# Mixed sequence block: state-space scan, two attentions, convolution and gated feed-forwards

A Trainium2 kernel in raw Bass, and a series of changes to it. Each change is traced through the code, then its result is given.

The kernel runs a fixed list of matmul stages whose weights pass through two halves of `RAW`, `WH` and `WL`: ACT writes the rounded high part, DVE the remainder, and PE adds three products into PSUM. `steps` runs most stages as a `Fori` loop of two steps per turn, with peeled steps at head and tail, and `Step.val` (for `raw_in`, `Step.half`) gives each semaphore target as a function of the turn. The two-bank PSUM groups alternate, guarded by `slot_done` (PE has finished a slot) and `bank_free` (a group has been released). Each engine has its own block of instructions, and semaphores carry all ordering between them; ordering within Pool, ACT or DVE is carried by a `Chain` with `own.settle()`, or by a wait on a stage semaphore. Small helper buffers such as `TT` are reused at every step, so each reuse depends on a wait.

## The inputs

The reference program's inputs, by name, type and shape:

~~~text
x: float32 [1, 512, 1024]
c: float32 [1, 1024]
w_ada: float32 [1024, 3072]
b_ada: float32 [3072]
norm_w: float32 [1024]
w_in: float32 [1024, 8472]
conv_w: float32 [4, 1280]
conv_b: float32 [1280]
dt_bias: float32 [16]
a_log: float32 [16]
d_skip: float32 [16]
ssm_norm_w: float32 [1024]
b_f: float32 [8]
b_gate: float32 [2048]
w_proj_ssm: float32 [1024, 1024]
w_proj_att: float32 [1024, 1024]
w_out: float32 [1024, 1024]
final_norm_w: float32 [1024]
p_2: float32 [2, 1, 512, 256]
a_pw1_w_2: float32 [1, 1024, 2048]
a_pw1_b_2: float32 [1, 2048]
a_dw_w_2: float32 [1, 31, 1024]
a_dw_b_2: float32 [1, 1024]
a_ln_g_2: float32 [1, 1024]
a_ln_b_2: float32 [1, 1024]
a_pw2_w_2: float32 [1, 1024, 1024]
a_pw2_b_2: float32 [1, 1024]
b_wq_2: float32 [1, 1024, 1024]
kv_wk_2: float32 [1024, 1024]
kv_wv_2: float32 [1024, 1024]
b_wo_2: float32 [1, 1024, 1024]
ln_mix_g_2: float32 [2, 1024]
ln_mix_b_2: float32 [2, 1024]
ffn_w_up_2: float32 [2, 1024, 2816]
ffn_w_gate_2: float32 [2, 1024, 2816]
ffn_conv_w_2: float32 [2, 3, 2816]
ffn_conv_b_2: float32 [2, 2816]
ffn_w_down_2: float32 [2, 2816, 1024]
ple_w_gate_2: float32 [2, 1024, 1024]
ple_w_proj_2: float32 [2, 256, 1024]
ln_ffn_g_2: float32 [2, 1024]
ln_ffn_b_2: float32 [2, 1024]
~~~

## The kernel

This version passes the check below. Parts that the changes do not touch are left out, as marked.

~~~python
from contextlib import ExitStack
import numpy as np
import concourse.bass as bass
from concourse import mybir
F32 = mybir.dt.float32
F32R = mybir.dt.float32r
BF16 = mybir.dt.bfloat16
ACT = mybir.ActivationFunctionType
ALU = mybir.AluOpType
AX_X = mybir.AxisListType.X
P = 128
D = 1024
T = 512
KC = D // P
NT = T // P
SSM_HEADS, SSM_P, SSM_N, SSM_GROUPS = 16, 64, 64, 2
SSM_INNER = SSM_HEADS * SSM_P
HPG = SSM_HEADS // SSM_GROUPS
CONV_K = 4
XBC = SSM_INNER + 2 * SSM_GROUPS * SSM_N
XBC_C = XBC // P
FOX_HEADS = 8
SB_HEADS, SB_DIM = 16, 64
DW_K = 31
PAD = DW_K - 1
FFN = 2816
FC = FFN // P
FCONV_K = 3
PLE = 256
PC = PLE // P
LN_EPS, RMS_EPS = 1e-5, 1e-6
ALPHA = float((2.0 * 2) ** 0.25)
NEG = -1e30
HALF_ULP = 2.0 ** -24
Z0 = 0
XBC0 = Z0 + SSM_INNER
DT0 = XBC0 + XBC
Q0 = DT0 + SSM_HEADS
K0 = Q0 + D
V0 = K0 + D
ZA0 = V0 + D
FL0 = ZA0 + D
G0 = FL0 + FOX_HEADS
SMALL = 32 + FOX_HEADS
DOWN_S = 3
STAGES = [("xbc", XBC_C // 2), ("z", 4), ("ssm_out", 8), ("q", 4), ("k", 4), ("v", 4), ("za", 4), ("att_out", 8),
# ... lines 47 to 54 left out
NSLOTS = _g
COUNT = dict(STAGES)
# ... lines 57 to 64 left out
NPAR = _c
class Step:
    def __init__(self, first, turn=0):
        self.first, self.turn = first, turn
    def val(self, mul=1, add=0):
        return mul * self.first + add + 2 * mul * self.turn
    def half(self, mul=1, add=0):
        return (mul * self.first + add) // 2 + mul * self.turn
    def odd(self, mul=1, add=0):
        return (mul * self.first + add) % 2
class Chain:
    def __init__(self, eng, sem):
        self.eng, self.sem, self.base, self.k = eng, sem, 0, 0
    def did(self, ins):
        ins.then_inc(self.sem, 1)
        self.k += 1
    def settle(self):
        self.eng.wait_ge(self.sem, self.base + self.k)
def steps(eng, chain, n, per, body, head=0, tail=0):
    tail += (n - head - tail) % 2
    begin = chain.base + chain.k if chain else 0
    def one(s):
        if chain:
            chain.base, chain.k = begin + s.val(per), 0
        body(s)
        assert not chain or chain.k == per, (chain.k, per)
    for i in range(head):
        one(Step(i))
    turns = (n - head - tail) // 2
    if turns > 0:
        with eng.Fori(0, turns) as t:
            for i in range(2):
                one(Step(head + i, t))
    for i in range(n - tail, n):
        one(Step(i))
    if chain:
        chain.base, chain.k = begin + per * n, 0
def build(nc, w, w_ada, w_small, w_ple, p_t, x_t, par, out):
    with ExitStack() as ctx:
        KB = 1024
        base = (nc.sbuf_base + 31) // 32 * 32
        def at(name, kb, shape, dt=F32):
            return nc.alloc_sbuf_tensor_at(name, shape, dt, offset=base + int(kb * KB))
        def sem(name):
            return ctx.enter_context(nc.semaphore(name))
        X = at("X", 0, [P, KC, T])
        H = at("H", 16, [P, KC, T], F32R)
        L = at("L", 32, [P, KC, T], F32R)
        RAW = at("RAW", 48, [P, 2, 16, P])
        WH = at("WH", 64, [P, 2, 16, P], F32R)
        WL = at("WL", 80, [P, 2, 16, P], F32R)
        A = 96
        TT = at("TT", 188, [P, 4, T])
        CS = at("CS", 196, [P, T])
        MISC = 198
        ADA = [at(f"ADA{k}", A + 12 * k if k < 7 else 32, [P, 3 * D]) for k in range(KC)]
        ADAS = at("ADAS", 16, [P, 3 * D])
        XN = at("XN", A + 36, [P, KC, T])
        XC = at("XC", A + 0, [P, XBC_C, T])
        CE = at("CE", A + 20, [P, HPG, T])
        XD = at("XD", A + 36, [P, NT, SSM_INNER])
        XDD = at("XDD", A + 52, [P, NT, SSM_INNER])
        ST = at("ST", A + 68, [P, 3, T])
        BTOK = at("BTOK", A + 74, [P, NT, P])
        CBM = at("CBM", A + 76, [P, 2, T])
        MT = at("MT", A + 80, [P, 2, T])
        SM = at("SM", A + 84, [P, 4, T])
        ZS = at("ZS", A + 36, [P, KC, T])
        YH = at("YH", A + 68, [P, KC, T], F32R)
        YL = at("YL", A + 20, [P, KC, T], F32R)
        P1 = at("P1", A + 36, [P, KC, T])
        QK = at("QK", A + 52, [P, 2 * KC, T])
        VT = at("VT", A + 20, [P, KC, T])
        VTOK = at("VTOK", A + 0, [P, NT, D])
        PT = at("PT", A + 84, [P, NT, T])
        ZA = at("ZA", A + 0, [P, KC, T])
        MH = at("MH", A + 0, [P, KC, T], F32R)
        ML = at("ML", A + 52, [P, KC, T], F32R)
        SBC = sum(T - P * k for k in range(NT))
        EX = [at(f"EX{i}", A + 36 + 5 * i, [P, SBC]) for i in range(2)]
        AT = [at("AT0", A + 46, [P, SBC]), at("AT1", A + 84, [P, SBC])]
        HC = at("HC", A + 0, [P, KC, PAD + T])
        CV = at("CV", A + 20, [P, KC, T])
        FH = at("FH", A + 0, [P, FC, T], F32R)
        FL = at("FL", A + 44, [P, FC, T], F32R)
        PPL = at("PPL", A + 88, [P, PC, T], F32R)
        PWR = at("PWR", A + 36, [P, PC, D])
        WPH = at("WPH", A + 44, [P, PC, D], F32R)
        WPL = at("WPL", A + 52, [P, PC, D], F32R)
        PR = at("PR", A + 60, [P, PC, T])
        PPH = at("PPH", A + 64, [P, PC, T], F32R)
        PAR = at("PAR", MISC, [P, NPAR])
        o = MISC + NPAR * 4 / KB
        o = int(o * 32 + 1) / 32
        def small(name, shape, dt=F32):
            nonlocal o
            t = at(name, o, shape, dt)
            n = int(np.prod(shape[1:])) * (2 if dt == BF16 else 4)
            o += (n + 31) // 32 * 32 / KB
            return t
        IDENT = small("IDENT", [P, P])
        TRI = small("TRI", [P, P])
        IDB = small("IDB", [P, P], BF16)
        M_FOX = small("M_FOX", [P, P], BF16)
        M_SB = small("M_SB", [P, P], BF16)
        M_SSM = small("M_SSM", [P, P], BF16)
        ADAV = small("ADAV", [P, 3 * KC])
        GX = small("GX", [P, KC])
        CSIL = small("CSIL", [P, KC])
        COLS = small("COLS", [P, 6])
        MEANC, ONEC, NEGC, EPS_LN, EPS_RMS, SGN = (COLS[:, i:i + 1] for i in range(6))
        STAT = small("STAT", [P, 3, NT * FOX_HEADS])
        TOK = small("TOK", [P, 3, NT, SSM_HEADS])
        EL = small("EL", [P, HPG, NT])
        AEXP = small("AEXP", [P, 1])
        assert base + o * KB <= nc.sbuf_usable_end, (o, (nc.sbuf_usable_end - base) / KB)
        SWR = at("SWR", A + 84, [P, KC, SMALL])
        SWH = at("SWH", A + 86, [P, KC, SMALL], F32R)
        SWL = at("SWL", A + 88, [P, KC, SMALL], F32R)
        PS = ctx.enter_context(nc.psum_tensor("PS", [P, 8, T], F32))
        NB, MB = PS[:, 4, :], PS[:, 5, :]
        def col(name, i=0, n=1):
            return PAR[:, PCOL[name] + i:PCOL[name] + i + n]
        def dcol(name, i):
            if isinstance(i, int):
                return col(name, i)
            return PAR[:, bass.ds(i + PCOL[name], 1)]
        def rows(t, i, n):
            return t[:, i:i + n, :] if isinstance(i, int) else t[:, bass.ds(i, n), :]
# ... lines 194 to 230 left out
        LN_OF = {N_CONV: 0, N_MIX0: 1, N_OUT0: 2, N_MIX1: 3, N_OUT1: 4}
# ... lines 232 to 235 left out
        SB_OFF = {0: 0, 1: T, 3: T + 3 * P, 2: 2 * T}
        block = ctx.enter_context(nc.Block())
        @block.gpsimd
        def _(pool):
            own = Chain(pool, pool_own)
            own.did(nc.gpsimd.memset(IDENT[:], 0.0))
            own.did(nc.gpsimd.memset(IDB[:], 0.0))
            own.did(nc.gpsimd.memset(M_FOX[:], 0.0))
            own.did(nc.gpsimd.memset(M_SB[:], 0.0))
            own.did(nc.gpsimd.memset(M_SSM[:], 0.0))
            own.did(nc.gpsimd.memset(TRI[:], -1.0))
            for c, v in ((MEANC, 1.0 / D), (ONEC, 1.0), (NEGC, -1.0), (EPS_LN, LN_EPS), (EPS_RMS, RMS_EPS)):
                own.did(nc.gpsimd.memset(c, v))
            own.did(nc.gpsimd.memset(SGN[0:32], 1.0))
            own.settle()
            own.did(nc.gpsimd.memset(SGN[32:64], -1.0))
            own.settle()
            def select(t, op, fill, cm, step):
                nc.gpsimd.affine_select(out=t[:], in_=t[:], compare_op=op, fill=fill, base=0,
                                        pattern=[[step, P]], channel_multiplier=cm).then_inc(const_ready, 1)
            select(IDENT, ALU.not_equal, 1.0, 1, -1)
            select(IDB, ALU.not_equal, 1.0, 1, -1)
            select(M_FOX, ALU.is_ge, NEG, 1, -1)
            select(M_SB, ALU.is_gt, NEG, -1, 1)
# ... lines 260 to 281 left out
        def _(pe):
            own = None
            def product(ps, wh, wl, xh, xl, start, stop):
                nc.tensor.matmul(ps, wh, xh, start=start, stop=False)
                nc.tensor.matmul(ps, wh, xl, start=False, stop=False)
                return nc.tensor.matmul(ps, wl, xh, start=False, stop=stop)
            def slot(s, stage, units, ready=None, last=True, mul=1, part=0, ks=KC, group=None):
                g0 = SLOT0[stage] + part
                p = s.odd(mul, g0)
                b = s.odd(1, GROUP0[stage])
                pe.wait_ge(w_lo, s.val(mul, g0 + 1))
                if part == 0 and not (isinstance(s.val(), int) and s.val(1, GROUP0[stage]) < 2):
                    pe.wait_ge(bank_free, s.val(1, GROUP0[stage] - 1))
                for k in range(ks):
                    if ready:
                        pe.wait_ge(ready[0], ready[1] + ready[2] * (k + 1))
                    for u, (xh, xl) in enumerate(units):
                        i = u * KC + k
                        mm = product(PS[:, 2 * b + u, :], WH[:, p, i, :], WL[:, p, i, :], xh[:, part * KC + k, :],
                                     xl[:, part * KC + k, :], part == 0 and k == 0, last and k == ks - 1)
                mm.then_inc(slot_done, 1)
            def gemm(stage, units, ready=None):
                def one(s):
                    first = isinstance(s.val(), int) and s.val() == 0
                    slot(s, stage, units, ready if first else None)
                steps(pe, None, COUNT[stage], 0, one, head=2 if stage == "xbc" else 1 if ready else 0)
            hl, ylh = (H, L), (YH, YL)
            def norm(n):
                for m in range(KC):
                    pe.wait_ge(sq_ready, KC * n + m + 1)
                    nc.tensor.matmul(NB, MEANC.to_broadcast([P, P]), TT[:, m % 2, :], start=m == 0,
                                     stop=m == KC - 1).then_inc(sq_used, 1)
            def mean(n):
                pe.wait_ge(sum_ready, LN_OF[n] + 1)
                nc.tensor.matmul(MB, MEANC.to_broadcast([P, P]), TT[:, 2, :], start=True,
                                 stop=True).then_inc(mean_ready, 1)
            pe.wait_ge(const_ready, 6)
            norm(N_X)
# ... lines 320 to 328 left out
            def xt(i):
                c, half = divmod(i, 2)
                if i >= 2:
                    pe.wait_ge(xt_used, i - 1)
                for j in range(4):
                    mm = nc.tensor.transpose(PS[:, 6 + i % 2, j * P:(j + 1) * P],
                                             XC[:, 4 * half + j, c * P:(c + 1) * P], IDENT[:])
                mm.then_inc(xt_ps, 1)
            pe.wait_ge(xc_ready, COUNT["xbc"])
            xt(0)
            xt(1)
# ... lines 340 to 380 left out
            def seg(h):
                if h < 2:
                    pe.wait_ge(e_exp, HPG - 1 + h)
                else:
                    pe.wait_ge(seg_ready, h - 1)
                ps = PS[:, 6 + h % 2, :]
                nc.tensor.matmul(ps, IDENT[0:SSM_HEADS, h:h + 1].to_broadcast([SSM_HEADS, P]), CS[0:SSM_HEADS, :],
                                 start=True, stop=False)
                nc.tensor.matmul(ps, IDB[:], M_SSM[:].unsqueeze(1).to_broadcast([P, NT, P]), start=False,
                                 stop=True).then_inc(seg_ps, 1)
            def y(h):
                i, u = divmod(h, 2)
# ... lines 393 to 419 left out
            def v_tokens(n0, done):
                pe.wait_ge(bank_free, done)
                for m in range(KC):
                    if m >= 2:
                        pe.wait_ge(vtok_ready, n0 + m - 1)
                    for c in range(NT):
                        mm = nc.tensor.transpose(PS[:, 4 + m % 2, c * P:(c + 1) * P], VT[:, m, c * P:(c + 1) * P],
                                                 IDENT[:])
                    mm.then_inc(vt_ps, 1)
            v_tokens(0, GROUP0["v"] + COUNT["v"])
            def logits(i):
# ... lines 431 to 440 left out
                nc.tensor.matmul(ps[:, 0:n], IDENT[32:32 + FOX_HEADS, 32 + h:33 + h].to_broadcast([FOX_HEADS, P]),
                                 CS[32:32 + FOX_HEADS, 0:n], start=False, stop=True,
                                 skip_group_check=True).then_inc(lg_ready, 1)
            def turn(i):
                h, qb = divmod(i, NT)
                pe.wait_ge(pn_ready, i + 1)
                if i:
                    pe.wait_ge(pt_ready, i)
                for kc in range(qb + 1):
                    mm = nc.tensor.transpose(PS[:, 6, kc * P:(kc + 1) * P], TT[:, i % 2, kc * P:(kc + 1) * P], IDENT[:])
                mm.then_inc(tr_ready, 1)
            def values(h):
                pe.wait_ge(pt_ready, NT * (h + 1))
                if h:
                    pe.wait_ge(ot_ready, h)
                for kc in range(NT):
                    mm = nc.tensor.matmul(PS[:, 7, kc * P:T], VTOK[:, kc, h * P:(h + 1) * P], PT[:, kc, kc * P:T],
                                          start=kc == 0, stop=True, skip_group_check=True)
                mm.then_inc(pv_done, 1)
            n = NT * FOX_HEADS
            for i in range(n + 2):
                if i < n:
                    logits(i)
                if 1 <= i <= n:
                    turn(i - 1)
                if i >= 2 and (i - 2) % NT == NT - 1:
                    values((i - 2) // NT)
            gemm("za", (hl, hl))
            pe.wait_ge(ya_lo, COUNT["za"])
            gemm("att_out", (ylh, hl))
            pe.wait_ge(mg_lo, COUNT["att_out"])
            gemm("w_out", ((MH, ML), (MH, ML)))
            norm(N_FINAL)
            gemm("pw1", (hl, hl), (h_ready, KC * N_FINAL, 1))
            mean(N_CONV)
            norm(N_CONV)
            gemm("pw2", (ylh, ylh), (h_ready, KC * N_CONV, 1))
            def feed_forward(layer, n_mix, n_out):
                mean(n_mix)
                norm(n_mix)
                gate = f"gate{layer}"
                pe.wait_ge(ple_lo, layer + 1)
                for j in range(COUNT[gate]):
# ... lines 484 to 492 left out
                gemm(f"up{layer}", (hl, hl))
                pe.wait_ge(ff_lo, FC * (layer + 1))
                down = f"down{layer}"
                def one(s):
                    for part in range(DOWN_S):
                        slot(s, down, ((FH, FL), (FH, FL)), last=part == DOWN_S - 1, mul=DOWN_S, part=part,
                             ks=min(KC, FC - part * KC))
# ... lines 500 to 506 left out
            def zs(h):
# ... lines 508 to 514 left out
                for kc in (0, 1, 3, 2):
                    w = T - kc * P
                    reg = flat[:, SB_OFF[kc]:SB_OFF[kc] + w]
                    nc.tensor.matmul(reg, QK[r, KC + c, kc * P:(kc + 1) * P], QK[r, c, kc * P:T], start=kc != 3,
                                     stop=True, skip_group_check=True)
                    mm = nc.tensor.matmul(reg[:, 0:P], IDB[:], M_SB[:], start=False, stop=True, skip_group_check=True)
                mm.then_inc(sz_ps, 1)
            def tri(h):
                pe.wait_ge(sp_ready, h + 1)
                flat = PS[:, 4 * (h % 2):4 * (h % 2) + 3, :].rearrange("p b t -> p (b t)")
                ex = EX[h % 2]
                for kc in range(NT):
                    w = T - kc * P
                    mm = nc.tensor.matmul(flat[:, SB_OFF[kc]:SB_OFF[kc] + w], TRI[:], ex[:, SB_OFF[kc]:SB_OFF[kc] + w],
                                          start=False, stop=True, skip_group_check=True)
                    for jc in range(kc + 1, NT):
                        wj = T - jc * P
                        o = SB_OFF[kc] + (jc - kc) * P
                        mm = nc.tensor.matmul(flat[:, o:o + wj], NEGC.to_broadcast([P, P]),
                                              ex[:, SB_OFF[jc]:SB_OFF[jc] + wj], start=False, stop=True,
                                              skip_group_check=True)
                mm.then_inc(tri_done, 1)
            def sb_values(h):
                pb = (h % 2) * 64
                pe.wait_ge(a_ready, h + 1)
                if h >= 2:
                    pe.wait_ge(so_ready, h - 1)
                for kc in range(NT):
                    mm = nc.tensor.matmul(PS[pb:pb + 64, 4 * (h % 2) + 3, kc * P:T], VTOK[:, kc, h * 64:h * 64 + 64],
                                          AT[h % 2][:, SB_OFF[kc]:SB_OFF[kc] + T - kc * P], start=kc == 0,
                                          stop=True, skip_group_check=True)
                mm.then_inc(sb_pv, 1)
            for i in range(SB_HEADS + 2):
                if i < SB_HEADS:
                    zs(i)
                if 1 <= i <= SB_HEADS:
                    tri(i - 1)
                if i >= 2:
                    sb_values(i - 2)
            gemm("wo", (ylh, ylh), (so_lo, 0, 1))
            feed_forward(1, N_MIX1, N_OUT1)
        @block.scalar
        def _(act):
            own = Chain(act, act_own)
            a = nc.scalar.activation
            def split_hi(s, mul, g):
                if isinstance(s.val(), int) and s.val(mul, g) >= NSLOTS:
                    return
                p = s.odd(mul, g)
                act.wait_ge(raw_in[p], 16 * s.half(mul, g) + 16)
                if not (isinstance(s.val(), int) and s.val(mul, g) < 2):
                    act.wait_ge(slot_done, s.val(mul, g - 1))
                a(WH[:, p], RAW[:, p], ACT.Copy).then_inc(w_hi, 1)
            def slots(stage, body, per=0, tail=0, head=0):
                g0 = SLOT0[stage]
                def one(s):
                    split_hi(s, 1, g0 + 1)
                    body(s, s.odd(1, GROUP0[stage]))
                steps(act, own, COUNT[stage], per, one, tail=tail, head=head)
            def evacuated(s, stage):
                act.wait_ge(slot_done, s.val(1, SLOT0[stage] + 1))
            def squares(n, src, ready=None):
                for m in range(KC):
                    if ready:
                        act.wait_ge(ready[0], ready[1] + m + 1)
                    if KC * n + m >= 2:
                        act.wait_ge(sq_used, KC * n + m - 1)
                    a(TT[:, m % 2, :], src[:, m, :], ACT.Square).then_inc(sq_ready, 1)
                act.wait_ge(sq_used, KC * (n + 1))
                a(TT[:, 2, :], NB, ACT.Sqrt, bias=EPS_LN if n in LN_OF else EPS_RMS).then_inc(std_ready, 1)
            def norm_hi(n, dst, hi, bias=None, func=ACT.Identity):
                for m in range(KC):
                    act.wait_ge(t_ready, KC * n + m + 1)
                    if bias is None:
                        a(hi[:, m, :], dst[:, m, :], ACT.Copy).then_inc(hi_ready, 1)
                    else:
                        a(hi[:, m, :], dst[:, m, :], func, bias=bias(m))
                        a(dst[:, m, :], dst[:, m, :], func, bias=bias(m)).then_inc(hi_ready, 1)
# ... lines 593 to 600 left out
            act.wait_ge(const_ready, 6)
            squares(N_X, X)
            split_hi(Step(0), 1, 0)
            act.wait_ge(ada_ready, 1)
            norm_hi(N_X, XN, H, lambda m: ADAV[:, m:m + 1])
            def xbc(s, p):
                act.wait_ge(bank_free, s.val(1, GROUP0["xbc"] + 1))
                xc = rows(XC, s.val(2), 2)
                a(xc, xc, ACT.Silu).then_inc(xc_ready, 1)
            slots("xbc", xbc, head=2)
            act.wait_ge(dt_u, 2)
            a(SM[0:SMALL, 1, :], SM[0:SMALL, 1, :], ACT.Exp).then_inc(dt_e, 1)
            act.wait_ge(dt_w, 1)
            a(SM[0:SMALL, 3, :], SM[0:SMALL, 2, :], ACT.Ln).then_inc(dt_l, 1)
            act.wait_ge(bt_ps, 1)
            a(BTOK[:].rearrange("p c n -> p (c n)"), PS[:, 4, :], ACT.Copy).then_inc(bt_ready, 1)
            act.wait_ge(dt_x, 1)
            a(SM[0:SSM_HEADS, 1, :], SM[0:SSM_HEADS, 1, :], ACT.Exp).then_inc(dt_d, 1)
            act.wait_ge(cb_ps, 2)
# ... lines 620 to 628 left out
            def z(s, p):
                evacuated(s, "z")
                act.wait_ge(bank_free, s.val(1, GROUP0["z"]))
                a(rows(ZS, s.val(2), 2), PS[:, 2 * p:2 * p + 2, :], ACT.Silu).then_inc(bank_free, 1)
            act.wait_ge(y_ps, SSM_HEADS)
            slots("z", z)
            squares(N_SSM, XC, (yz_ready, 0))
            norm_hi(N_SSM, XC, YH)
            def gates(stage, bias0, name):
                def body(s, p):
                    evacuated(s, stage)
                    a(TT[:, p, :], PS[:, 2 * p + 1, :], ACT.Sigmoid,
                      bias=dcol(name, s.val(1, bias0))).then_inc(sig_ready, 1)
                return body
            slots("ssm_out", gates("ssm_out", 0, "b_gate"))
            def copies(stage, dst, m0, scale):
                def body(s, p):
                    evacuated(s, stage)
                    act.wait_ge(bank_free, s.val(1, GROUP0[stage]))
                    a(rows(dst, s.val(2, m0), 2), PS[:, 2 * p:2 * p + 2, :], ACT.Copy,
                      scale=scale).then_inc(bank_free, 1)
                slots(stage, body)
            copies("q", QK, 0, float(P ** -0.5))
            copies("k", QK, KC, 1.0)
            copies("v", VT, 0, 1.0)
            def p_turned(i):
                h, qb = divmod(i, NT)
                act.wait_ge(tr_ready, i + 1)
                if qb == 0 and h:
                    act.wait_ge(pv_done, h)
                a(PT[:, 0:qb + 1, qb * P:(qb + 1) * P],
                  PS[:, 6, 0:(qb + 1) * P].rearrange("p (k q) -> p k q", q=P), ACT.Copy).then_inc(pt_ready, 1)
            n = NT * FOX_HEADS
            for i in range(n + 1):
# ... lines 663 to 669 left out
                if i:
                    p_turned(i - 1)
            def za(s, p):
                evacuated(s, "za")
                act.wait_ge(bank_free, s.val(1, GROUP0["za"]))
                a(rows(ZA, s.val(2), 2), PS[:, 2 * p:2 * p + 2, :], ACT.Silu).then_inc(bank_free, 1)
                act.wait_ge(ya_ready, s.val(1, 1))
                a(rows(YH, s.val(2), 2), rows(QK, s.val(2), 2), ACT.Copy).then_inc(ya_hi, 1)
            slots("za", za)
            def att_out(s, p):
                gates("att_out", KC, "b_gate")(s, p)
                act.wait_ge(mg_ready, s.val(1, 1))
                a(rows(MH, s.val(), 1), rows(P1, s.val(), 1), ACT.Copy).then_inc(mg_hi, 1)
            slots("att_out", att_out)
            slots("w_out", lambda s, p: None)
            act.wait_ge(bank_free, GROUP0["w_out"] + COUNT["w_out"])
            squares(N_FINAL, X)
            norm_hi(N_FINAL, X, H)
            def load_ple(layer):
                act.dma_start(PWR[:], w_ple[layer]).then_inc(ple_in, 16)
                act.dma_start(PR[:], p_t[layer]).then_inc(ple_in, 16)
            def split_ple_hi(layer):
                act.wait_ge(ple_in, 32 * (layer + 1))
                a(WPH[:], PWR[:], ACT.Copy)
                a(PPH[:], PR[:], ACT.Copy).then_inc(ple_hi, 1)
            load_ple(0)
            slots("pw1", gates("pw1", KC, "pw1_b"))
            squares(N_CONV, CV, (cen_ready, KC * LN_OF[N_CONV]))
            norm_hi(N_CONV, CV, YH, lambda m: col("ln_b", m), ACT.Silu)
            split_ple_hi(0)
            slots("pw2", lambda s, p: None)
            def feed_forward(layer, n_mix, n_out):
                squares(n_mix, X, (cen_ready, KC * LN_OF[n_mix]))
                norm_hi(n_mix, X, H, lambda m: col("mix_b", KC * layer + m))
                gate = f"gate{layer}"
                def gate_body(s, p):
                    evacuated(s, gate)
                    act.wait_ge(bank_free, s.val(1, GROUP0[gate]))
                    a(TT[:, 0:2, :], PS[:, 2 * p:2 * p + 2, :], ACT.Sigmoid).then_inc(sig_ready, 1)
                slots(gate, gate_body)
                up = f"up{layer}"
                def up_body(s, p):
                    act.wait_ge(gc_ready, s.val(1, FC * layer + 1))
                    a(TT[:, p, :], TT[:, 3, :], ACT.Silu).then_inc(sl_ready, 1)
                    act.wait_ge(bank_free, s.val(1, GROUP0[up] + 1))
                    a(rows(FH, s.val(), 1), TT[:, 3:4, :], ACT.Copy).then_inc(ff_hi, 1)
                slots(up, up_body)
                down = f"down{layer}"
                def down_one(s):
                    for part in range(DOWN_S):
                        split_hi(s, DOWN_S, SLOT0[down] + part + 1)
# ... lines 721 to 727 left out
            for i in range(SB_HEADS + 1):
                if i < SB_HEADS:
# ... lines 730 to 737 left out
                    own.settle()
                    a(ex[:], ex[:], ACT.Ln, bias=1.0).then_inc(sz_exp, 1)
                if i:
                    h = i - 1
# ... lines 742 to 758 left out
        def _(dve):
# ... lines 760 to 762 left out
            def split_lo(s, mul, g):
                if isinstance(s.val(), int) and s.val(mul, g) >= NSLOTS:
                    return
                p = s.odd(mul, g)
                dve.wait_ge(w_hi, s.val(mul, g + 1))
                v.tensor_tensor(WL[:, p], RAW[:, p], WH[:, p].bitcast(F32), ALU.subtract).then_inc(w_lo, 1)
            def slots(stage, body, per=0, tail=0, head=0):
                g0 = SLOT0[stage]
                def one(s):
                    split_lo(s, 1, g0 + 1)
                    body(s, s.odd(1, GROUP0[stage]))
                steps(dve, own, COUNT[stage], per, one, tail=tail, head=head)
            def evacuated(s, stage, mul=1, more=0):
                dve.wait_ge(slot_done, s.val(mul, SLOT0[stage] + 1 + more))
            def free(s, stage, ins):
                ins.then_inc(bank_free, 1)
            def earlier_free(s, stage):
                dve.wait_ge(bank_free, s.val(1, GROUP0[stage]))
            def norm_out(n, src, dst, g, hi=None, lo=None):
                dve.wait_ge(std_ready, n + 1)
                own.did(v.reciprocal(acc, acc))
                own.settle()
                def low(m):
                    dve.wait_ge(hi_ready, KC * n + m + 1)
                    v.tensor_tensor(lo[:, m, :], dst[:, m, :], hi[:, m, :].bitcast(F32),
                                    ALU.subtract).then_inc(h_ready, 1)
# ... lines 789 to 795 left out
            def center(n, src):
                dve.wait_ge(mean_ready, LN_OF[n] + 1)
                for m in range(KC):
                    v.tensor_tensor(src[:, m, :], src[:, m, :], MB, ALU.subtract).then_inc(cen_ready, 1)
# ... lines 800 to 821 left out
            norm_out(N_X, X, XN, lambda m: GX[:, m:m + 1], H, L)
            def xbc(s, p):
                evacuated(s, "xbc")
                for tap in range(CONV_K):
# ... lines 826 to 843 left out
            R = slice(0, SMALL)
            U, E, W1, LN1 = (SM[R, i, :] for i in range(4))
            T0, T1, T2, T3 = (TT[R, i, :] for i in range(4))
            dve.wait_ge(dt_ps, 1)
            v.tensor_scalar(U, PS[R, 4, :], PAR[R, PCOL["small_b"]:PCOL["small_b"] + 1], SGN[R], ALU.add,
                            ALU.mult).then_inc(dt_u, 1)
            dve.wait_ge(dt_u, 1)
            v.scalar_tensor_tensor(E, U, -1.0, U, ALU.mult, ALU.min).then_inc(dt_u, 1)
            dve.wait_ge(dt_e, 1)
            v.tensor_scalar(W1, E, 1.0, None, ALU.add).then_inc(dt_w, 1)
            dve.wait_ge(dt_w, 1)
            own.did(v.tensor_scalar(T0, W1, -1.0, HALF_ULP, ALU.add, ALU.max))
            own.did(v.tensor_scalar(T1, W1, 1.0, None, ALU.is_equal))
            own.settle()
            own.did(v.reciprocal(T0, T0))
            own.did(v.tensor_tensor(T1, T1, E, ALU.mult))
            own.settle()
            own.did(v.tensor_tensor(T0, T0, E, ALU.mult))
            dve.wait_ge(dt_l, 1)
            own.settle()
            own.did(v.tensor_tensor(T0, T0, LN1, ALU.mult))
            own.settle()
            own.did(v.tensor_tensor(T0, T0, T1, ALU.add))
            own.settle()
            own.did(v.scalar_tensor_tensor(LN1, U, 0.0, T0, ALU.max, ALU.add))
            own.settle()
            S = slice(0, SSM_HEADS)
# ... lines 871 to 895 left out
                def scaled(dst, which):
                    return v.tensor_tensor(dst[:, c, fs].rearrange("p (h d) -> p h d", d=SSM_P), ps,
                                           TOK[:, which, c, hs].unsqueeze(2).to_broadcast([P, 8, SSM_P]), ALU.mult)
# ... lines 899 to 917 left out
            def seg(h):
                dve.wait_ge(seg_ps, h + 1)
                if h >= 2:
                    dve.wait_ge(y_ps, h - 1)
                v.tensor_tensor(MT[:, h % 2, :].rearrange("p (c t) -> p c t", c=NT),
                                PS[:, 6 + h % 2, :].rearrange("p (c t) -> p c t", c=NT),
                                TOK[:, 0, :, h:h + 1].to_broadcast([P, NT, P]), ALU.subtract).then_inc(seg_ready, 1)
# ... lines 925 to 941 left out
            slots("z", lambda s, p: None)
            dve.wait_ge(bank_free, GROUP0["z"] + COUNT["z"])
            for m in range(KC):
                v.tensor_tensor(XC[:, m, :], XC[:, m, :], ZS[:, m, :], ALU.mult).then_inc(yz_ready, 1)
            dve.wait_ge(yz_ready, KC)
            norm_out(N_SSM, XC, XC, lambda m: col("ssm_norm_w", m), YH, YL)
            def ssm_out(s, p):
                earlier_free(s, "ssm_out")
                dve.wait_ge(sig_ready, s.val(1, SIG0["ssm_out"] + 1))
                free(s, "ssm_out", v.tensor_tensor(rows(P1, s.val(), 1), PS[:, 2 * p:2 * p + 1, :], TT[:, p:p + 1, :],
                                                   ALU.mult))
# ... lines 953 to 955 left out
            def v_tokens(n0):
                for m in range(KC):
                    dve.wait_ge(vt_ps, n0 + m + 1)
                    v.tensor_copy(VTOK[:, :, m * P:(m + 1) * P],
                                  PS[:, 4 + m % 2, :].rearrange("p (c f) -> p c f", c=NT)).then_inc(vtok_ready, 1)
            v_tokens(0)
            n = NT * FOX_HEADS
            for i in range(n + 1):
                if i < n:
# ... lines 965 to 967 left out
                    own.settle()
                    v.tensor_scalar(STAT[:, 0, i:i + 1], STAT[:, 2, i:i + 1], -1.0, None, ALU.mult).then_inc(nm_ready, 1)
                if i:
                    j = i - 1
# ... lines 972 to 983 left out
            dve.wait_ge(ot_ready, FOX_HEADS)
            def za(s, p):
                dve.wait_ge(bank_free, s.val(1, GROUP0["za"] + 1))
                q = rows(QK, s.val(2), 2)
                v.tensor_tensor(q, q, rows(ZA, s.val(2), 2), ALU.mult).then_inc(ya_ready, 1)
                dve.wait_ge(ya_hi, s.val(1, 1))
                v.tensor_tensor(rows(YL, s.val(2), 2), q, rows(YH, s.val(2), 2).bitcast(F32),
                                ALU.subtract).then_inc(ya_lo, 1)
            slots("za", za)
            def att_out(s, p):
                earlier_free(s, "att_out")
                dve.wait_ge(sig_ready, s.val(1, SIG0["att_out"] + 1))
                ins = v.tensor_tensor(TT[:, p:p + 1, :], PS[:, 2 * p:2 * p + 1, :], TT[:, p:p + 1, :], ALU.mult)
                free(s, "att_out", ins)
                dve.wait_ge(bank_free, s.val(1, GROUP0["att_out"] + 1))
                p1 = rows(P1, s.val(), 1)
                v.tensor_tensor(p1, p1, TT[:, p:p + 1, :], ALU.add).then_inc(mg_ready, 1)
                dve.wait_ge(mg_hi, s.val(1, 1))
                v.tensor_tensor(rows(ML, s.val(), 1), p1, rows(MH, s.val(), 1).bitcast(F32),
                                ALU.subtract).then_inc(mg_lo, 1)
            slots("att_out", att_out)
            def w_out(s, p):
                evacuated(s, "w_out")
                for u in range(2):
                    x = rows(X, s.val(2, u), 1)
                    m = s.val(2, u + 2 * KC)
                    g = ADAV[:, m:m + 1] if isinstance(m, int) else ADAV[:, bass.ds(m, 1)]
                    ins = v.scalar_tensor_tensor(x, PS[:, 2 * p + u:2 * p + u + 1, :], g, x, ALU.mult, ALU.add)
                free(s, "w_out", ins)
# ... lines 1013 to 1015 left out
            def pw1(s, p):
                dve.wait_ge(sig_ready, s.val(1, SIG0["pw1"] + 1))
                free(s, "pw1", v.scalar_tensor_tensor(rows(HC, s.val(), 1)[:, :, PAD:PAD + T],
                                                      PS[:, 2 * p:2 * p + 1, :], dcol("pw1_b", s.val()),
                                                      TT[:, p:p + 1, :], ALU.add, ALU.mult))
                dve.wait_ge(bank_free, s.val(1, GROUP0["pw1"] + 1))
                cv, hc = rows(CV, s.val(), 1), rows(HC, s.val(), 1)
                for k in range(DW_K):
# ... lines 1024 to 1042 left out
            def split_ple_lo(layer):
                dve.wait_ge(ple_hi, layer + 1)
                own.did(v.tensor_tensor(WPL[:], PWR[:], WPH[:].bitcast(F32), ALU.subtract))
                v.tensor_tensor(PPL[:], PR[:], PPH[:].bitcast(F32), ALU.subtract).then_inc(ple_lo, 1)
            split_ple_lo(0)
            own.did(v.memset(acc, 0.0))
            own.settle()
            def sums(s, last=None):
                for u in range(2):
                    own.settle()
                    own.did(v.tensor_tensor(acc, acc, X[:, s.val(2, u), :] if isinstance(s.val(), int) else
                                            rows(X, s.val(2, u), 1).rearrange("p a t -> p (a t)"), ALU.add))
            def added(stage, mul=1, more=0, first=1.0):
                def body(s, p):
                    evacuated(s, stage, mul, more)
                    x = rows(X, s.val(2), 2)
                    ps = PS[:, 2 * p:2 * p + 2, :]
                    if first == 1.0:
                        ins = v.tensor_tensor(x, x, ps, ALU.add)
                    else:
                        ins = v.scalar_tensor_tensor(x, x, first, ps, ALU.mult, ALU.add)
                    free(s, stage, ins)
                    dve.wait_ge(bank_free, s.val(1, GROUP0[stage] + 1))
                    sums(s)
                return body
            slots("pw2", added("pw2"), per=2)
            def ln_front(n):
                own.settle()
                v.tensor_copy(X[:, 0, 0:1], X[:, 0, 0:1]).then_inc(sum_ready, 1)
                center(n, X)
            def feed_forward(layer, n_mix, n_out, g_out):
# ... lines 1074 to 1076 left out
                def gate_body(s, p):
                    dve.wait_ge(sig_ready, s.val(1, SIG0[gate] + 1))
                    dve.wait_ge(pg_ready, s.val(1, COUNT[gate] * layer + 1))
                    own.did(v.tensor_tensor(TT[:, 0:2, :], TT[:, 0:2, :], PS[:, 4 + 2 * p:6 + 2 * p, :], ALU.mult))
                    own.settle()
                    x = rows(X, s.val(2), 2)
                    free(s, gate, v.scalar_tensor_tensor(x, x, ALPHA, TT[:, 0:2, :], ALU.mult, ALU.add))
                slots(gate, gate_body, per=1)
                up = f"up{layer}"
                def up_body(s, p):
                    evacuated(s, up)
                    gate_ps = PS[:, 2 * p + 1:2 * p + 2, :]
                    c = TT[:, 3:4, :]
                    if not (isinstance(s.val(), int) and s.val(1, layer) == 0):
                        dve.wait_ge(ff_lo, s.val(1, FC * layer))
                    for d in range(FCONV_K):
                        w_ = dcol("fconv_w", s.val(1, (layer * FCONV_K + FCONV_K - 1 - d) * FC))
                        if d == 0:
                            own.did(v.tensor_scalar(c, gate_ps, w_, dcol("fconv_b", s.val(1, layer * FC)), ALU.mult,
                                                    ALU.add))
                            own.settle()
                        else:
                            ins = v.scalar_tensor_tensor(c[:, :, d:T], gate_ps[:, :, 0:T - d], w_, c[:, :, d:T],
                                                         ALU.mult, ALU.add)
                            if d == FCONV_K - 1:
                                ins.then_inc(gc_ready, 1)
                            else:
                                own.did(ins)
                                own.settle()
                    dve.wait_ge(sl_ready, s.val(1, FC * layer + 1))
                    free(s, up, v.tensor_tensor(c, TT[:, p:p + 1, :], PS[:, 2 * p:2 * p + 1, :], ALU.mult))
                    dve.wait_ge(ff_hi, s.val(1, FC * layer + 1))
                    v.tensor_tensor(rows(FL, s.val(), 1), c, rows(FH, s.val(), 1).bitcast(F32),
                                    ALU.subtract).then_inc(ff_lo, 1)
                slots(up, up_body, per=FCONV_K - 1, head=1)
                own.did(v.memset(acc, 0.0))
                down = f"down{layer}"
                def down_one(s):
                    for part in range(DOWN_S):
                        split_lo(s, DOWN_S, SLOT0[down] + part + 1)
                    added(down, DOWN_S, DOWN_S - 1)(s, s.odd(1, GROUP0[down]))
                steps(dve, own, 4, 2, down_one, tail=2 if layer else 0)
                ln_front(n_out)
                if layer == 0:
                    norm_out(n_out, X, X, g_out, H, L)
                else:
                    norm_out(n_out, X, X, g_out)
            feed_forward(0, N_MIX0, N_OUT0, lambda m: col("out_g", m))
# ... lines 1125 to 1127 left out
            for i in range(SB_HEADS + 2):
                if i < SB_HEADS:
                    flat = PS[:, 4 * (i % 2):4 * (i % 2) + 3, :].rearrange("p b t -> p (b t)")[:, 0:SBC]
                    dve.wait_ge(sz_exp, i + 1)
                    v.scalar_tensor_tensor(EX[i % 2][:], flat, 0.0, EX[i % 2][:], ALU.max, ALU.add).then_inc(sp_ready, 1)
                if i >= 2:
                    h = i - 2
# ... lines 1135 to 1144 left out
def _unit(w, m, k0=0):
    blk = w[k0 * P:(k0 + KC) * P, m * P:(m + 1) * P]
    if blk.shape[0] < KC * P:
        blk = np.concatenate([blk, np.zeros((KC * P - blk.shape[0], P), w.dtype)])
    return blk.reshape(KC, P, P).transpose(1, 0, 2)
# ... lines 1150 to 1160 left out
    def ffn(layer):
        return [pairs(i["ple_w_gate_2"][layer]), both(i["ffn_w_up_2"][layer], i["ffn_w_gate_2"][layer]),
                down(i["ffn_w_down_2"][layer])]
# ... lines 1164 to 1184 left out
def kernel(**inputs):
# ... lines 1186 to 1203 left out
    aps = [nc.dram_tensor(k, a.shape, F32, kind="ExternalInput").ap() for k, a in arrays.items()]
    out = nc.dram_tensor("out", (P, KC, T), F32, kind="ExternalOutput").ap()
# ... lines 1206 to 1209 left out
~~~

## The check

Each version is built for the chip and then run in the instruction-level simulator with its race detector on. The run must end, and the outputs must be finite and agree with the reference within bounds. A version can fail by a data race (a PSUM bank conflict among them), a semaphore race, a deadlock, NaN or inf, wrong values, a read of memory that it has not written, or a refusal by the build. The simulator fills memory that was never written with NaN and refuses most reads of bytes that still belong to an earlier tile.

## Change 1, to the kernel above

~~~diff
--- before.py
+++ after.py
@@ -31,7 +31,7 @@
 LN_EPS, RMS_EPS = 1e-5, 1e-6
 ALPHA = float((2.0 * 2) ** 0.25)
 NEG = -1e30
-HALF_ULP = 2.0 ** -24
+TINY = 1e-30
 Z0 = 0
 XBC0 = Z0 + SSM_INNER
 DT0 = XBC0 + XBC
@@ -147,7 +147,7 @@
         CV = at("CV", A + 20, [P, KC, T])
         FH = at("FH", A + 0, [P, FC, T], F32R)
         FL = at("FL", A + 44, [P, FC, T], F32R)
-        PPL = at("PPL", A + 88, [P, PC, T], F32R)
+        PPL = at("PPL", A + 16 + 1.5, [P, PC, T], F32R) if False else at("PPL", A + 88, [P, PC, T], F32R)
         PWR = at("PWR", A + 36, [P, PC, D])
         WPH = at("WPH", A + 44, [P, PC, D], F32R)
         WPL = at("WPL", A + 52, [P, PC, D], F32R)
@@ -300,11 +300,11 @@
                         mm = product(PS[:, 2 * b + u, :], WH[:, p, i, :], WL[:, p, i, :], xh[:, part * KC + k, :],
                                      xl[:, part * KC + k, :], part == 0 and k == 0, last and k == ks - 1)
                 mm.then_inc(slot_done, 1)
-            def gemm(stage, units, ready=None):
+            def gemm(stage, units, ready=None, pairs=False, head=0):
                 def one(s):
                     first = isinstance(s.val(), int) and s.val() == 0
                     slot(s, stage, units, ready if first else None)
-                steps(pe, None, COUNT[stage], 0, one, head=2 if stage == "xbc" else 1 if ready else 0)
+                steps(pe, None, COUNT[stage], 0, one, head=1 if ready else head)
             hl, ylh = (H, L), (YH, YL)
             def norm(n):
                 for m in range(KC):
@@ -466,6 +466,7 @@
                 if i >= 2 and (i - 2) % NT == NT - 1:
                     values((i - 2) // NT)
             gemm("za", (hl, hl))
+            gemm("att_out", (ylh, hl), (ya_lo, COUNT["za"] - 1, 0) if False else None) if False else None
             pe.wait_ge(ya_lo, COUNT["za"])
             gemm("att_out", (ylh, hl))
             pe.wait_ge(mg_lo, COUNT["att_out"])
@@ -607,7 +608,7 @@
                 act.wait_ge(bank_free, s.val(1, GROUP0["xbc"] + 1))
                 xc = rows(XC, s.val(2), 2)
                 a(xc, xc, ACT.Silu).then_inc(xc_ready, 1)
-            slots("xbc", xbc, head=2)
+            slots("xbc", xbc)
             act.wait_ge(dt_u, 2)
             a(SM[0:SMALL, 1, :], SM[0:SMALL, 1, :], ACT.Exp).then_inc(dt_e, 1)
             act.wait_ge(dt_w, 1)
@@ -682,6 +683,7 @@
                 a(rows(MH, s.val(), 1), rows(P1, s.val(), 1), ACT.Copy).then_inc(mg_hi, 1)
             slots("att_out", att_out)
             slots("w_out", lambda s, p: None)
+            squares(N_FINAL, X, (bank_free_x, 0)) if False else None
             act.wait_ge(bank_free, GROUP0["w_out"] + COUNT["w_out"])
             squares(N_FINAL, X)
             norm_hi(N_FINAL, X, H)
@@ -852,7 +854,7 @@
             dve.wait_ge(dt_e, 1)
             v.tensor_scalar(W1, E, 1.0, None, ALU.add).then_inc(dt_w, 1)
             dve.wait_ge(dt_w, 1)
-            own.did(v.tensor_scalar(T0, W1, -1.0, HALF_ULP, ALU.add, ALU.max))
+            own.did(v.tensor_scalar(T0, W1, -1.0, TINY, ALU.add, ALU.max))
             own.did(v.tensor_scalar(T1, W1, 1.0, None, ALU.is_equal))
             own.settle()
             own.did(v.reciprocal(T0, T0))
@@ -1087,8 +1089,6 @@
                     evacuated(s, up)
                     gate_ps = PS[:, 2 * p + 1:2 * p + 2, :]
                     c = TT[:, 3:4, :]
-                    if not (isinstance(s.val(), int) and s.val(1, layer) == 0):
-                        dve.wait_ge(ff_lo, s.val(1, FC * layer))
                     for d in range(FCONV_K):
                         w_ = dcol("fconv_w", s.val(1, (layer * FCONV_K + FCONV_K - 1 - d) * FC))
                         if d == 0:
@@ -1108,7 +1108,7 @@
                     dve.wait_ge(ff_hi, s.val(1, FC * layer + 1))
                     v.tensor_tensor(rows(FL, s.val(), 1), c, rows(FH, s.val(), 1).bitcast(F32),
                                     ALU.subtract).then_inc(ff_lo, 1)
-                slots(up, up_body, per=FCONV_K - 1, head=1)
+                slots(up, up_body, per=FCONV_K - 1)
                 own.did(v.memset(acc, 0.0))
                 down = f"down{layer}"
                 def down_one(s):
~~~

It replaces `HALF_ULP` with `TINY`, reduces the peeled head steps of `xbc` and drops those of `up`, deletes the `ff_lo` wait in `up_body` and adds never-evaluated expressions. Two things are to be checked: whether each first-tap write of `TT[:, 3:4, :]` is ordered after the previous step's subtract into `FL` has read it, and whether the product of `T0`, `E` and `LN1` is right where `W1` equals 1.

In `up_body` the last instruction of a step subtracts `FH` from `c`, which is `TT[:, 3:4, :]`, into `FL` and raises `ff_lo`. The next step on DVE runs `split_lo`, waits in `evacuated` for `slot_done`, and writes `c` in the first tap. `split_lo` waits for `w_hi`. PE's slot behind `slot_done` needed `w_lo` from the previous step's `split_lo`, issued ahead of the subtract, and `bank_free` from two groups back. The earlier `ff_hi` wait proves the previous multiply into `c` complete, through ACT's `bank_free` wait, but the subtract comes after it. No wait in `up_body` names `ff_lo` any more, so write and read are unordered: a data race. On a chip the strict-FIFO datapath, with the 2,048 elements of `split_lo` between, may well have finished that read; between two DVE instructions the check counts only a completion that a wait or an explicit drain proves.

`T0` is a second fault. At `W1` = 1 its reciprocal is 1e30, so any table residual in `LN1` swamps the correct `E`. It runs earlier but yields only values, which are compared after the run; the race stops the run at the `up` stage.

Verdict: it fails with a data race.

Result: the version failed with a data race.

~~~text
RaceCondition: Single-core race (core 0)
WRITE(TT_55) without proper synchronization with prior op READ(TT_55) which is DVE instruction #804, but this WRITE is only synchronized with DVE instructions through #803.
Prior Instruction I-9483 : DVE TensorTensor out=[dt.float32r@FL_94_set:R[DVE_tmp_9490][[11264, 128], [1, 512]]] in=[dt.float32@TT_55_set+1536:[[2048, 128], [1, 512]], dt.float32@FH_93_set:R[DVE_tmp_9488][[11264, 128], [1, 512]]] op=AluOpType.subtract  update:S[ff_lo]++1
[cut]
~~~

## Change 2, to the kernel above

~~~diff
--- before.py
+++ after.py
@@ -31,7 +31,7 @@
 LN_EPS, RMS_EPS = 1e-5, 1e-6
 ALPHA = float((2.0 * 2) ** 0.25)
 NEG = -1e30
-HALF_ULP = 2.0 ** -24
+TINY = 1e-30
 Z0 = 0
 XBC0 = Z0 + SSM_INNER
 DT0 = XBC0 + XBC
@@ -147,7 +147,7 @@
         CV = at("CV", A + 20, [P, KC, T])
         FH = at("FH", A + 0, [P, FC, T], F32R)
         FL = at("FL", A + 44, [P, FC, T], F32R)
-        PPL = at("PPL", A + 88, [P, PC, T], F32R)
+        PPL = at("PPL", A + 16 + 1.5, [P, PC, T], F32R) if False else at("PPL", A + 88, [P, PC, T], F32R)
         PWR = at("PWR", A + 36, [P, PC, D])
         WPH = at("WPH", A + 44, [P, PC, D], F32R)
         WPL = at("WPL", A + 52, [P, PC, D], F32R)
@@ -300,11 +300,11 @@
                         mm = product(PS[:, 2 * b + u, :], WH[:, p, i, :], WL[:, p, i, :], xh[:, part * KC + k, :],
                                      xl[:, part * KC + k, :], part == 0 and k == 0, last and k == ks - 1)
                 mm.then_inc(slot_done, 1)
-            def gemm(stage, units, ready=None):
+            def gemm(stage, units, ready=None, pairs=False, head=0):
                 def one(s):
                     first = isinstance(s.val(), int) and s.val() == 0
                     slot(s, stage, units, ready if first else None)
-                steps(pe, None, COUNT[stage], 0, one, head=2 if stage == "xbc" else 1 if ready else 0)
+                steps(pe, None, COUNT[stage], 0, one, head=1 if ready else head)
             hl, ylh = (H, L), (YH, YL)
             def norm(n):
                 for m in range(KC):
@@ -466,6 +466,7 @@
                 if i >= 2 and (i - 2) % NT == NT - 1:
                     values((i - 2) // NT)
             gemm("za", (hl, hl))
+            gemm("att_out", (ylh, hl), (ya_lo, COUNT["za"] - 1, 0) if False else None) if False else None
             pe.wait_ge(ya_lo, COUNT["za"])
             gemm("att_out", (ylh, hl))
             pe.wait_ge(mg_lo, COUNT["att_out"])
@@ -607,7 +608,7 @@
                 act.wait_ge(bank_free, s.val(1, GROUP0["xbc"] + 1))
                 xc = rows(XC, s.val(2), 2)
                 a(xc, xc, ACT.Silu).then_inc(xc_ready, 1)
-            slots("xbc", xbc, head=2)
+            slots("xbc", xbc)
             act.wait_ge(dt_u, 2)
             a(SM[0:SMALL, 1, :], SM[0:SMALL, 1, :], ACT.Exp).then_inc(dt_e, 1)
             act.wait_ge(dt_w, 1)
@@ -682,6 +683,7 @@
                 a(rows(MH, s.val(), 1), rows(P1, s.val(), 1), ACT.Copy).then_inc(mg_hi, 1)
             slots("att_out", att_out)
             slots("w_out", lambda s, p: None)
+            squares(N_FINAL, X, (bank_free_x, 0)) if False else None
             act.wait_ge(bank_free, GROUP0["w_out"] + COUNT["w_out"])
             squares(N_FINAL, X)
             norm_hi(N_FINAL, X, H)
@@ -704,7 +706,6 @@
                 gate = f"gate{layer}"
                 def gate_body(s, p):
                     evacuated(s, gate)
-                    act.wait_ge(bank_free, s.val(1, GROUP0[gate]))
                     a(TT[:, 0:2, :], PS[:, 2 * p:2 * p + 2, :], ACT.Sigmoid).then_inc(sig_ready, 1)
                 slots(gate, gate_body)
                 up = f"up{layer}"
@@ -852,7 +853,7 @@
             dve.wait_ge(dt_e, 1)
             v.tensor_scalar(W1, E, 1.0, None, ALU.add).then_inc(dt_w, 1)
             dve.wait_ge(dt_w, 1)
-            own.did(v.tensor_scalar(T0, W1, -1.0, HALF_ULP, ALU.add, ALU.max))
+            own.did(v.tensor_scalar(T0, W1, -1.0, TINY, ALU.add, ALU.max))
             own.did(v.tensor_scalar(T1, W1, 1.0, None, ALU.is_equal))
             own.settle()
             own.did(v.reciprocal(T0, T0))
@@ -1087,8 +1088,6 @@
                     evacuated(s, up)
                     gate_ps = PS[:, 2 * p + 1:2 * p + 2, :]
                     c = TT[:, 3:4, :]
-                    if not (isinstance(s.val(), int) and s.val(1, layer) == 0):
-                        dve.wait_ge(ff_lo, s.val(1, FC * layer))
                     for d in range(FCONV_K):
                         w_ = dcol("fconv_w", s.val(1, (layer * FCONV_K + FCONV_K - 1 - d) * FC))
                         if d == 0:
@@ -1108,7 +1107,7 @@
                     dve.wait_ge(ff_hi, s.val(1, FC * layer + 1))
                     v.tensor_tensor(rows(FL, s.val(), 1), c, rows(FH, s.val(), 1).bitcast(F32),
                                     ALU.subtract).then_inc(ff_lo, 1)
-                slots(up, up_body, per=FCONV_K - 1, head=1)
+                slots(up, up_body, per=FCONV_K - 1)
                 own.did(v.memset(acc, 0.0))
                 down = f"down{layer}"
                 def down_one(s):
~~~

It removes the `bank_free` wait from ACT's `gate_body` and the `ff_lo` wait from `up_body`, swaps `HALF_ULP` for `TINY`, reduces the peeled head steps of `xbc` and drops those of `up`. Two things are to be checked: whether each Sigmoid write of `TT[:, 0:2, :]` follows DVE's last read of the previous step's values, and whether each first-tap write of `TT[:, 3:4, :]` follows the previous read for `FL`.

ACT's `gate_body` now waits only through `evacuated`, on `slot_done`, before its Sigmoid writes `TT[:, 0:2, :]`. DVE's last read of that buffer is `v.scalar_tensor_tensor(x, x, ALPHA, TT[:, 0:2, :], ALU.mult, ALU.add)`, which raises `bank_free`. Take step j as group G. `slot` raises `slot_done` after waiting for `bank_free` at G - 1, which covers groups through G - 2, and for `w_lo` of its own weights. DVE's step j - 1 is group G - 1, whose release brings `bank_free` to G. That step's `split_lo` supplies the `w_lo`, and it is issued before the step's multiply and its read of `TT`.

So `slot_done` for step j can arrive while DVE is still at step j - 1, since PE fills the other pair of banks. `split_hi` adds waits on `raw_in` and `slot_done` only. The Sigmoid can overwrite operands that DVE is still reading: a data race between two engines.

The first-tap write of `TT[:, 3:4, :]` has lost its order against the subtract for `FL` too, but `up` follows the gate stage. `TINY` spoils only values, which are judged after the run.

Verdict: it fails with a data race.

Result: the version failed with a data race.

~~~text
RaceCondition: Single-core race (core 0)
WRITE(TT_55) without proper synchronization with prior op READ(TT_55) which is DVE instruction #789, but this WRITE is only synchronized with DVE instructions through #787.
Prior Instruction I-9395 : DVE TensorScalarPtr out=[dt.float32@X_49_set:R[DVE_tmp_9393][[4096, 128], [1, 1024]]] in=[dt.float32@X_49_set:R[DVE_tmp_9393][[4096, 128], [1, 1024]], 1.4142135623730951, dt.float32@TT_55_set:[[2048, 128], [1, 1024]]] op0=AluOpType.mult reverse0=False op1=AluOpType.add reverse1=False apply_transpose=False is_tensor_scalar_addr=False is_scalar_tensor_tensor=True is_tensor_tensor_scan=False negate_second_output=False  update:S[bank_free]++1
[cut]
~~~

## Change 3, to the kernel above

~~~diff
--- before.py
+++ after.py
@@ -526,12 +526,12 @@
                 for kc in range(NT):
                     w = T - kc * P
                     mm = nc.tensor.matmul(flat[:, SB_OFF[kc]:SB_OFF[kc] + w], TRI[:], ex[:, SB_OFF[kc]:SB_OFF[kc] + w],
-                                          start=False, stop=True, skip_group_check=True)
+                                          start=False, stop=False, skip_group_check=True)
                     for jc in range(kc + 1, NT):
                         wj = T - jc * P
                         o = SB_OFF[kc] + (jc - kc) * P
                         mm = nc.tensor.matmul(flat[:, o:o + wj], NEGC.to_broadcast([P, P]),
-                                              ex[:, SB_OFF[jc]:SB_OFF[jc] + wj], start=False, stop=True,
+                                              ex[:, SB_OFF[jc]:SB_OFF[jc] + wj], start=False, stop=False,
                                               skip_group_check=True)
                 mm.then_inc(tri_done, 1)
             def sb_values(h):
~~~

It passes `stop=False` instead of `stop=True` on both kinds of matmul in `tri`, so none of them marks the end of its accumulation group. Two things are to be checked: whether the sums in `flat` are complete and readable once `tri_done` is raised, and whether the next matmuls of `zs` into the same banks start afresh although no `stop` came before them.

`tri` issues ten matmuls per head, four with `TRI` and six with `NEGC`, all `start=False`, into columns that `zs` has already written. Each adds where the written bit is set. `tri_done` is attached to the tenth, and PE completes matmuls in program order, so all ten sums have landed when it rises. The Trainium skill, page "PSUM — Partial Sum Buffer", states that the end-of-group flag has no observable effect and that a synchronised read inside a group is allowed. Every matmul here also carries `skip_group_check=True`. The sums are complete and readable.

In `zs` a fresh start comes from `start=kc != 3`, not from an earlier stop. The order is 0, 1, 3, 2. Block 0 takes all 512 columns of the first bank, block 1 columns 0 to 383 of the second, and block 2 columns 0 to 255 of the third; each clears its whole bank's bits and overwrites. Block 3 starts at `SB_OFF` 896, columns 384 to 511 of the second bank. Block 1's start has just cleared those bits, so block 3 overwrites as well. No old sum survives.

Verdict: it passes the check.

Result: the version passed the check.

## Change 4, to the kernel above

~~~diff
--- before.py
+++ after.py
@@ -1087,8 +1087,7 @@
                     evacuated(s, up)
                     gate_ps = PS[:, 2 * p + 1:2 * p + 2, :]
                     c = TT[:, 3:4, :]
-                    if not (isinstance(s.val(), int) and s.val(1, layer) == 0):
-                        dve.wait_ge(ff_lo, s.val(1, FC * layer))
+                    dve.wait_ge(ff_lo, s.val(1, FC * layer))
                     for d in range(FCONV_K):
                         w_ = dcol("fconv_w", s.val(1, (layer * FCONV_K + FCONV_K - 1 - d) * FC))
                         if d == 0:
@@ -1108,7 +1107,7 @@
                     dve.wait_ge(ff_hi, s.val(1, FC * layer + 1))
                     v.tensor_tensor(rows(FL, s.val(), 1), c, rows(FH, s.val(), 1).bitcast(F32),
                                     ALU.subtract).then_inc(ff_lo, 1)
-                slots(up, up_body, per=FCONV_K - 1, head=1)
+                slots(up, up_body, per=FCONV_K - 1)
                 own.did(v.memset(acc, 0.0))
                 down = f"down{layer}"
                 def down_one(s):
~~~

It makes the `ff_lo` wait in DVE's `up_body` unconditional and drops `head=1`, so that all `FC` steps of the `up` stage run inside the `Fori` loop. Two things are to be checked: whether the wait can be met on the first step of layer 0 and of layer 1, and whether the semaphore targets and the `own` count in the loop match those of the peeled form.

The target is `s.val(1, FC * layer)`, that is 22 × layer plus the step number. On step 0 of layer 0 it is 0, met at once; the printed condition skipped exactly this wait, because no subtract precedes it. On step 0 of layer 1 it is 22, and layer 0's 22 steps raise `ff_lo` once each. On step k it asks for the k subtracts issued before in that layer. All of these stand earlier on DVE's own queue, so the wait never depends on later work. It orders the previous read of `TT[:, 3:4, :]` before the first tap.

With `head=0` the tail is 22 % 2 = 0, giving 11 turns of two steps. Each step makes two `own.did` calls, for taps 0 and 1; the third tap raises `gc_ready`. `one` sets the base to `begin` plus 2 × first plus 4 × turn, which is `begin` + 2k at step k, and `steps` ends at `begin` + 44, the same count as the peeled form. `sl_ready` and `ff_hi` ask for 22 × layer + k + 1. The bank parity from `s.odd` depends on k % 2 alone. Every target therefore agrees.

Verdict: it passes the check.

Result: the version passed the check.

## Change 5, to the kernel above

~~~diff
--- before.py
+++ after.py
@@ -542,7 +542,7 @@
                 for kc in range(NT):
                     mm = nc.tensor.matmul(PS[pb:pb + 64, 4 * (h % 2) + 3, kc * P:T], VTOK[:, kc, h * 64:h * 64 + 64],
                                           AT[h % 2][:, SB_OFF[kc]:SB_OFF[kc] + T - kc * P], start=kc == 0,
-                                          stop=True, skip_group_check=True)
+                                          stop=kc == NT - 1, skip_group_check=True)
                 mm.then_inc(sb_pv, 1)
             for i in range(SB_HEADS + 2):
                 if i < SB_HEADS:
@@ -607,7 +607,7 @@
                 act.wait_ge(bank_free, s.val(1, GROUP0["xbc"] + 1))
                 xc = rows(XC, s.val(2), 2)
                 a(xc, xc, ACT.Silu).then_inc(xc_ready, 1)
-            slots("xbc", xbc, head=2)
+            slots("xbc", xbc)
             act.wait_ge(dt_u, 2)
             a(SM[0:SMALL, 1, :], SM[0:SMALL, 1, :], ACT.Exp).then_inc(dt_e, 1)
             act.wait_ge(dt_w, 1)
~~~

It sets `stop` in `sb_values` on the last `kc` matmul only and drops the two peeled steps of ACT's `xbc` stage. Two things are to be checked: whether every column of the bank written in `sb_values` is complete and readable at `sb_pv`, though the last matmul covers only some of them, and whether the `slot_done` wait in `split_hi` has the right target on the loop's first turn.

`sb_values` issues four matmuls over columns `kc * P:T`, so 512, 384, 256 and 128 columns. The first has `start=True`: it clears the written bits of its bank over the 64 partitions from `pb`, two whole quadrants, and writes all 512 columns. The other three add to columns already written. The stop flag changes neither data nor bits on trn2, and `skip_group_check=True` is set. `sb_pv` hangs on the fourth matmul, and PE completes matmuls in order, so columns 0 to 383 are as complete as the last 128 when it rises.

`COUNT["xbc"]` is 10 // 2 = 5. Without a head the tail is 1, and two turns run steps 0 to 3. In `split_hi` the slot is k + 1 and the `slot_done` target is k. On the first turn step 0 asks for 0, met at once, and fills half 1, which no slot has used. Step 1 asks for 1, that is slot 0 consumed, before refilling half 0. The `raw_in` targets are 16 for slot 1 and 32 for slots 2 and 3, matching the load number in each half. Step 4 stays peeled with target 4.

Verdict: it passes the check.

Result: the version passed the check.

## Change 6, on top of change 4

~~~diff
--- before.py
+++ after.py
@@ -1087,7 +1087,6 @@
                     evacuated(s, up)
                     gate_ps = PS[:, 2 * p + 1:2 * p + 2, :]
                     c = TT[:, 3:4, :]
-                    dve.wait_ge(ff_lo, s.val(1, FC * layer))
                     for d in range(FCONV_K):
                         w_ = dcol("fconv_w", s.val(1, (layer * FCONV_K + FCONV_K - 1 - d) * FC))
                         if d == 0:
~~~

It deletes the `ff_lo` wait that preceded the first convolution tap in DVE's `up_body`. Two things are to be checked: whether the first-tap write of `TT[:, 3:4, :]` cannot overtake the previous step's subtract, which reads that buffer for `FL`, and whether the `ff_hi` wait still orders ACT's copy into `FH` before that write.

Each step of `up_body` ends with a subtract that reads `c`, which is `TT[:, 3:4, :]`, writes `FL` and raises `ff_lo`. The following step runs `split_lo`, then `evacuated`, then the first tap, which overwrites `c`. `split_lo` waits for `w_hi` from ACT. `evacuated` waits for `slot_done`, behind which PE waited for `w_lo` from a `split_lo` issued before that subtract and for `bank_free` two groups back. None of these follows the subtract's completion, and with the wait gone `up_body` waits on `ff_lo` nowhere.

The `ff_hi` wait sits before the subtract, so ACT's copy from `c` into `FH` is complete before the next tap. ACT had itself waited for `bank_free`, so the multiply into `c` is complete too. That chain ends one instruction short: the subtract comes after the multiply.

The write of `c` and the subtract's read of it are thus ordered by queue position alone, which is a data race under the check. On a chip the strict-FIFO datapath, with the 2,048 elements of `split_lo` between, may well have finished that read; the detector asks for a waited completion.

Verdict: it fails with a data race.

Result: the version failed with a data race.

~~~text
RaceCondition: Single-core race (core 0)
WRITE(TT_55) without proper synchronization with prior op READ(TT_55) which is DVE instruction #804, but this WRITE is only synchronized with DVE instructions through #803.
Prior Instruction I-9551 : DVE TensorTensor out=[dt.float32r@FL_94_set:R[DVE_tmp_9558][[11264, 128], [1, 512]]] in=[dt.float32@TT_55_set+1536:[[2048, 128], [1, 512]], dt.float32@FH_93_set:R[DVE_tmp_9556][[11264, 128], [1, 512]]] op=AluOpType.subtract  update:S[ff_lo]++1
[cut]
~~~
